# Router slot numbering: merged prefix-count matmuls and separate signals for positions and expert totals

A Trainium2 kernel in raw Bass, reviewed for correctness before it was run.

## The reference

~~~python
import math
import jax, jax.numpy as jnp
from jax import lax
import numpy as np
D_MODEL = 2048
BATCH = 1
SEQ = 256
DEPTH = 2
HEAD_DIM = 128
N_HEADS_SB = 4
N_HEADS_DIL = 4
D_SB = N_HEADS_SB * HEAD_DIM
D_DIL = N_HEADS_DIL * HEAD_DIM
D_MIX = D_SB + D_DIL
D_IN = 3 * D_MIX
DILATED_CONFIGS = ((128, 1), (512, 4), (2048, 16))
SB_BLOCK = 128
D_FF = 5632
D_FF_EXPERT = 1408
N_EXPERTS = 8
TOP_K = 2
ROPE_THETA = 10000.0
EPS = 1e-6
NEG_INF = -1e30
N_DENSE = (DEPTH + 1) // 2
N_MOE = DEPTH // 2
kernel_name = "hymba_stickbreak_dilated_moe_trunk"
def rmsnorm(x, g):
    x32 = x.astype(jnp.float32)
    y = x32 * lax.rsqrt(jnp.mean(x32 * x32, axis=-1, keepdims=True) + EPS)
    return (y * g.astype(jnp.float32)).astype(x.dtype)
def rope_tables(positions):
    inv = ROPE_THETA ** (-jnp.arange(0, HEAD_DIM, 2, dtype=jnp.float32) / HEAD_DIM)
    ang = positions.astype(jnp.float32)[..., None] * inv
    cos = jnp.concatenate([jnp.cos(ang), jnp.cos(ang)], -1)[:, :, None, :]
    sin = jnp.concatenate([jnp.sin(ang), jnp.sin(ang)], -1)[:, :, None, :]
    return cos, sin
def apply_rope(x, cos, sin):
    x32 = x.astype(jnp.float32)
    x1, x2 = jnp.split(x32, 2, axis=-1)
    rot = jnp.concatenate([-x2, x1], axis=-1)
    return (x32 * cos + rot * sin).astype(x.dtype)
def stick_breaking(q, k, v):
    B, S, H, dh = q.shape
    C = SB_BLOCK
    nb = S // C
    scale = 1.0 / math.sqrt(dh)
    qt = q.astype(jnp.float32).transpose(0, 2, 1, 3) * scale
    kt = k.astype(jnp.float32).transpose(0, 2, 1, 3)
    vt = v.astype(jnp.float32).transpose(0, 2, 1, 3)
    ar = jnp.arange(C)
    incl = (ar[:, None] >= ar[None, :]).astype(jnp.float32)
    strict = ar[:, None] > ar[None, :]
    outs = []
    for n in range(nb):
        qn = qt[:, :, n * C:(n + 1) * C]
        z_d = jnp.einsum('bhtd,bhsd->bhts', qn, kt[:, :, n * C:(n + 1) * C])
        sp_d = jnp.where(strict, jnp.log1p(jnp.exp(z_d)), 0.0)
        r_d = jnp.einsum('bhtj,js->bhts', sp_d, incl)
        a_d = jnp.where(strict, jnp.exp(z_d - r_d), 0.0)
        o = jnp.einsum('bhts,bhsd->bhtd', a_d, vt[:, :, n * C:(n + 1) * C])
        if n > 0:
            ko = kt[:, :, :n * C].reshape(B, H, n, C, dh)
            vo = vt[:, :, :n * C].reshape(B, H, n, C, dh)
            z_o = jnp.einsum('bhtd,bhcsd->bhtcs', qn, ko)
            sp_o = jnp.log1p(jnp.exp(z_o))
            r_o = jnp.einsum('bhtcj,js->bhtcs', sp_o, incl)
            tot = r_o[..., 0]
            later = lax.cumsum(tot, axis=3, reverse=True) - tot + r_d[..., :1]
            a_o = jnp.exp(z_o - r_o - later[..., None])
            o = o + jnp.einsum('bhtcs,bhcsd->bhtd', a_o, vo)
        outs.append(o)
    o = jnp.concatenate(outs, axis=2)
    return o.transpose(0, 2, 1, 3).reshape(B, S, H * dh).astype(q.dtype)
def dilated_branch(q, k, v, steps, dil):
    B, S, H, dh = q.shape
    span = steps * dil
    Sp = -(-S // span) * span
    pad = [(0, 0), (0, Sp - S), (0, 0), (0, 0)]
    L = Sp // dil
    nb = L // steps
    scale = 1.0 / math.sqrt(dh)
    def regroup(t):
        t = jnp.pad(t.astype(jnp.float32), pad)
        return t.reshape(B, L, dil, H, dh).transpose(0, 2, 1, 3, 4).reshape(B, dil, nb, steps, H, dh)
    def with_prev(t):
        prev = jnp.concatenate([jnp.zeros_like(t[:, :, :1]), t[:, :, :-1]], axis=2)
        return jnp.concatenate([prev, t], axis=3)
    qs = regroup(q)
    kk = with_prev(regroup(k))
    vv = with_prev(regroup(v))
    s = jnp.einsum('brnqhd,brnkhd->brnhqk', qs, kk) * scale
    qi = jnp.arange(steps)[:, None]
    ki = jnp.arange(2 * steps)[None, :]
    dist = qi + steps - ki
    band = (dist >= 0) & (dist <= steps)
    has_prev = (jnp.arange(nb)[:, None, None] > 0) | (ki[None] >= steps)
    mask = (band[None] & has_prev)[:, None]
    s = jnp.where(mask, s, NEG_INF)
    m = jnp.max(s, axis=-1, keepdims=True)
    p = jnp.exp(s - m)
    den = jnp.sum(p, axis=-1, keepdims=True)
    o = jnp.einsum('brnhqk,brnkhd->brnqhd', p / den, vv)
    lse = (m + jnp.log(den))[..., 0]
    o = o.reshape(B, dil, L, H, dh).transpose(0, 2, 1, 3, 4).reshape(B, Sp, H, dh)[:, :S]
    lse = lse.transpose(0, 1, 2, 4, 3).reshape(B, dil, L, H).transpose(0, 2, 1, 3).reshape(B, Sp, H)[:, :S]
    return o, lse
def dilated_attention(q, k, v):
    B, S, H, dh = q.shape
    outs, lses = [], []
    for window, dil in DILATED_CONFIGS:
        o, l = dilated_branch(q, k, v, window // dil, dil)
        outs.append(o)
        lses.append(l)
    alpha = jax.nn.softmax(jnp.stack(lses, 0), axis=0)
    o = jnp.einsum('gbsh,gbshd->bshd', alpha, jnp.stack(outs, 0))
    return o.reshape(B, S, H * dh).astype(q.dtype)
def mixer_layer(x, cos, sin, g_norm, w_in, q_norm_sb, k_norm_sb, q_norm_dil, k_norm_dil,
                g_out_sb, g_out_dil, w_out):
    B, S, _ = x.shape
    h = rmsnorm(x, g_norm) @ w_in
    qa, ka, va, qb, kb, vb = jnp.split(
        h, [D_SB, 2 * D_SB, 3 * D_SB, 3 * D_SB + D_DIL, 3 * D_SB + 2 * D_DIL], axis=-1)
    heads = lambda t: t.reshape(B, S, -1, HEAD_DIM)
    o_sb = stick_breaking(rmsnorm(heads(qa), q_norm_sb), rmsnorm(heads(ka), k_norm_sb),
                          heads(va))
    qb = apply_rope(rmsnorm(heads(qb), q_norm_dil), cos, sin)
    kb = apply_rope(rmsnorm(heads(kb), k_norm_dil), cos, sin)
    o_dil = dilated_attention(qb, kb, heads(vb))
    o = jnp.concatenate([rmsnorm(o_sb, g_out_sb), rmsnorm(o_dil, g_out_dil)], axis=-1)
    return x + o @ w_out
def swiglu(x, wg, wu, wd):
    return (jax.nn.silu(x @ wg) * (x @ wu)) @ wd
def moe(xn, w_router, wg, wu, wd):
    B, S, D = xn.shape
    t = xn.reshape(-1, D)
    logits = (t @ w_router).astype(jnp.float32)
    top_vals, top_idx = lax.top_k(logits, TOP_K)
    gates = jax.nn.softmax(top_vals, axis=-1)
    comb = jnp.einsum('nk,nke->ne', gates, jax.nn.one_hot(top_idx, N_EXPERTS, dtype=jnp.float32))
    y = jnp.zeros_like(t)
    for e in range(N_EXPERTS):
        y = y + comb[:, e:e + 1].astype(t.dtype) * swiglu(t, wg[e], wu[e], wd[e])
    return y.reshape(B, S, D)
def setup_inputs(seed: int = 0) -> dict:
    key = jax.random.key(seed)
    ks = jax.random.split(key, 20)
    f32 = jnp.float32
    nrm = lambda k, shape, fan_in: jax.random.normal(k, shape, f32) * fan_in ** -0.5
    gain = lambda k, shape: 1.0 + 0.02 * jax.random.normal(k, shape, f32)
    x = jax.random.normal(ks[0], (BATCH, SEQ, D_MODEL), f32)
    positions = jnp.broadcast_to(jnp.arange(SEQ, dtype=jnp.int32)[None, :], (BATCH, SEQ))
    return {
        "x": x,
        "positions": positions,
        "norm_mix": gain(ks[1], (DEPTH, D_MODEL)),
        "w_in": nrm(ks[2], (DEPTH, D_MODEL, D_IN), D_MODEL),
        "q_norm_sb": gain(ks[3], (DEPTH, HEAD_DIM)),
        "k_norm_sb": gain(ks[4], (DEPTH, HEAD_DIM)),
        "q_norm_dil": gain(ks[5], (DEPTH, HEAD_DIM)),
        "k_norm_dil": gain(ks[6], (DEPTH, HEAD_DIM)),
        "out_norm_sb": gain(ks[7], (DEPTH, D_SB)),
        "out_norm_dil": gain(ks[8], (DEPTH, D_DIL)),
        "w_out": nrm(ks[9], (DEPTH, D_MIX, D_MODEL), D_MIX),
        "norm_ffn": gain(ks[10], (DEPTH, D_MODEL)),
        "w_gate_dense": nrm(ks[11], (N_DENSE, D_MODEL, D_FF), D_MODEL),
        "w_up_dense": nrm(ks[12], (N_DENSE, D_MODEL, D_FF), D_MODEL),
        "w_down_dense": nrm(ks[13], (N_DENSE, D_FF, D_MODEL), D_FF),
        "w_router": nrm(ks[14], (N_MOE, D_MODEL, N_EXPERTS), D_MODEL),
        "w_gate_moe": nrm(ks[15], (N_MOE, N_EXPERTS, D_MODEL, D_FF_EXPERT), D_MODEL),
        "w_up_moe": nrm(ks[16], (N_MOE, N_EXPERTS, D_MODEL, D_FF_EXPERT), D_MODEL),
        "w_down_moe": nrm(ks[17], (N_MOE, N_EXPERTS, D_FF_EXPERT, D_MODEL), D_FF_EXPERT),
    }
def reference(x, positions, norm_mix, w_in, q_norm_sb, k_norm_sb, q_norm_dil, k_norm_dil,
              out_norm_sb, out_norm_dil, w_out, norm_ffn, w_gate_dense, w_up_dense, w_down_dense,
              w_router, w_gate_moe, w_up_moe, w_down_moe):
    cos, sin = rope_tables(positions)
    for i in range(DEPTH):
        x = mixer_layer(x, cos, sin, norm_mix[i], w_in[i], q_norm_sb[i], k_norm_sb[i],
                        q_norm_dil[i], k_norm_dil[i], out_norm_sb[i], out_norm_dil[i], w_out[i])
        xn = rmsnorm(x, norm_ffn[i])
        j = i // 2
        if i % 2 == 0:
            x = x + swiglu(xn, w_gate_dense[j], w_up_dense[j], w_down_dense[j])
        else:
            x = x + moe(xn, w_router[j], w_gate_moe[j], w_up_moe[j], w_down_moe[j])
    return x
_drawn_inputs = setup_inputs
def setup_inputs(seed=0):
    import zlib
    import numpy as np
    out = dict(_drawn_inputs(seed))
    spreads = {}
    factors = {'q_norm_sb': 4.029, 'k_norm_sb': 4.703, 'q_norm_dil': 2.816}
    for name, (base, spread) in spreads.items():
        noise = np.random.default_rng([zlib.crc32(name.encode()), seed]).standard_normal(out[name].shape)
        drawn = base * np.exp(spread * noise) if base else spread * noise
        out[name] = __import__('jax').numpy.asarray(drawn.astype(out[name].dtype))
    for name, factor in factors.items():
        out[name] = (out[name] * factor).astype(out[name].dtype)
    return out
~~~

## The kernel before

This version passed the check below.

Parts that the change does not touch are left out, as marked.

~~~python
from contextlib import ExitStack
import numpy as np
import concourse.bass as bass
from concourse import mybir
F32 = mybir.dt.float32
F32R = mybir.dt.float32r
I32 = mybir.dt.int32
ALU = mybir.AluOpType
ACT = mybir.ActivationFunctionType
AX = mybir.AxisListType
P = 128
SEQ = 256
TILES = SEQ // P
D = 2048
KD = D // P
HEADS = 4
DH = 128
D_MIX = 2 * HEADS * DH
D_IN = 3 * D_MIX
LAYERS = 2
N_EXP = 8
FE = 1408
FC = FE // P
DENSE_SLICES = 4
EPS = 1e-6
BIG = 1e30
EXP_OVERFLOW = 88.72283
SCALE = DH ** -0.5
ROPE_THETA = 10000.0
NB = 512
PW = 2 * NB
RING = 11
LEAD = 6
IN_BLOCKS, OUT_BLOCKS, DBLOCKS = D_IN // NB, D // NB, D // NB
IN_PIECES, OUT_PIECES = KD // 2, D_MIX // P // 2
QK_BLOCKS = (0, 1, 3, 4)
X_BLOCKS = TILES * (D // NB)
XT_RUNS = ((0, 2), (2, 4), (4, 8), (8, 16))
WARM = 28
ROOTS = 8
GAINS = 2 * KD + 2 * HEADS + 2
IN_ORDER = (0, 1, 3, 4, 2, 5)
MIX_PIECES = IN_BLOCKS * IN_PIECES + OUT_BLOCKS * OUT_PIECES
W_OUT0 = IN_BLOCKS * IN_PIECES
P_TURN_SB, P_Z, P_R = {18 + 4 * h: h for h in range(HEADS)}, {19 + 4 * h: h for h in range(HEADS)}, {22 + 4 * h: h for h in range(HEADS)}
P_TURN_DIL, P_S, P_WT = {37 + 2 * h: h for h in range(HEADS)}, {38 + 2 * h: h for h in range(HEADS)}, {42 + 2 * h: h for h in range(HEADS)}
P_O_SB, P_OT_SB, P_O_DIL, P_OT_DIL = {41: 0, 43: 1}, 45, 50, 52
P_XT = {59: 0, 61: 1, 63: 2}
A_TURN_SB, A_SOFT, A_EXP = ({k + 1: h for k, h in t.items()} for t in (P_TURN_SB, P_Z, {23 + 4 * h: h for h in range(HEADS)}))
A_TURN_DIL, A_SMAX, A_WT = ({k + 1: h for k, h in t.items()} for t in (P_TURN_DIL, {39 + 2 * h: h for h in range(HEADS)}, P_WT))
A_ROOT = {9: 0, 17: 1, 25: 2, 33: 3}
A_O_SB, A_SQ_SB, A_OT_SB, A_ROOT_SB = {42: 0, 44: 1}, 45, 46, 47
A_O_DIL, A_OT_DIL, A_SQ_DIL, A_ROOT_DIL = 51, 53, 54, 56
A_SQ_X, A_XT = {59: 0, 61: 1, 63: 2}, {60: 0, 62: 1}
V_SQ = {8: 0, 16: 1, 24: 2, 32: 3}
V_SCALE = {10: (0, (0, 1)), 18: (1, (0, 1)), 26: (2, (0,)), 27: (2, (1,)), 34: (3, (0,)), 35: (3, (1,))}
V_SP, V_AZ = {21 + 4 * h: h for h in range(HEADS)}, {23 + 4 * h: h for h in range(HEADS)}
V_SMAX, V_W = {39 + 2 * h: h for h in range(HEADS)}, {41 + 2 * h: h for h in range(HEADS)}
V_OT_SB, V_MS_SB, V_INV_SB = 46, 46, 48
V_OT_DIL, V_MS_DIL, V_INV_DIL = 53, 55, 57
V_ADD_SB, V_ADD_DIL = {50 + 2 * d: d for d in range(DBLOCKS)}, {58: 0, 60: 1, 62: 2}
V_XT = {60: 0, 62: 1}
T_ADD, T_SQ, T_PE, T_HIGH, T_LOW, T_MS, T_ROOT, T_INV = 0, 1, 1, 2, 2, 2, 3, 4
GU_BLOCKS = 6
GU_PIECES = 44
DN_PIECES = 22
SLICE_PIECES = GU_PIECES + DN_PIECES
GW = 256
# ... lines 69 to 84 left out
SLOTS = P
PASSES = SEQ // SLOTS
TWO_PI_PARTS = (6.28125, 0.0019350051879882812, 3.019916e-07)
ROUND = 12582912.0
NEXT_GU = SLICE_PIECES - 8
E_BLOCK_END = {7: 1, 15: 2, 23: 3, 31: 4, 35: 5, 65: 6}
E_DOWN0 = 36
E_DOWN_END = {E_DOWN0 + (FC * (d + 1) - 1) // 2: d for d in range(DBLOCKS)}
E_TURN = {3: 0, 11: 1, 19: 2, 27: 3, 34: 4, 37: 5}
E_GATHER = {42: 0, 45: 1, 48: 2, 51: 3}
E_SCATTER = {44: (0, 0), 46: (0, 1), 49: (1, 0), 50: (1, 1), 55: (2, 0), 56: (2, 1), 60: (3, 0), 61: (3, 1)}
E_SELT, E_SELT_LAST = {62: 0, 63: 1}, {13: 0, 15: 1}
E_SELECT, E_INDEX = 8, 12
E_BACK = {8: 0, 17: 1, 26: 2, 35: 3}
D_TURN = {10: 0, 18: 1, 26: 2, 34: 3, 42: 4, 45: 5}
# ... lines 100 to 112 left out
def trunk(nc, x, x_t, positions, gains, w_in, q_norm_dil, k_norm_dil, w_out, norm_ffn, ffn_dense, w_router, ffn_moe,
          inv_freq, out):
    FFN = [dict(), dict()]
    MIX = []
# ... lines 117 to 131 left out
    SC_EXPERT = DBLOCKS * TILES
    n_tp += 8
    n_high, n_silu, n_sc = n_tp, DENSE_SLICES * GU_BLOCKS * TILES, 0
    PASS = []
    for n_pass in range(PASSES):
        tp_more, high_more = (len(v) for v in expert_groups(True, n_pass))
        tp_last, high_last = (len(v) for v in expert_groups(False, n_pass))
        n_st = TILES if n_pass else 0
        PASS.append(dict(piece=n_piece, gu=n_gu, dn=n_dn, tp0=n_tp, tp=n_tp + KD // 4 + n_st, tp_more=tp_more,
# ... lines 141 to 148 left out
    with ExitStack() as ctx:
        def sb(name, shape, dt=F32, where=ctx):
            return where.enter_context(nc.sbuf_tensor(name, shape, dt))
        def sem(name):
            return ctx.enter_context(nc.semaphore(name))
        with ExitStack() as scratch:
            RAWS = sb("raw_pieces", [P, RING, PW], F32, scratch)
        WL = sb("w_low", [P, RING, PW], F32R)
        WH = sb("w_high", [P, RING, PW], F32R)
        X = sb("x_resid", [P, TILES, D])
        TOK = sb("token_major", [P, TILES * 3 * D_MIX])
        XTH = sb("xT_high", [P, KD, SEQ], F32R)
        XTL = sb("xT_low", [P, KD, SEQ], F32R)
        with ExitStack() as scratch:
            PRE = sb("heads_scratch", [P, 2 * FC * SEQ], F32, scratch)
        HTH = sb("hT_high", [P, FC, SEQ], F32R)
        HTL = sb("hT_low", [P, FC, SEQ], F32R)
        with ExitStack() as scratch:
            ATT = sb("mixer_scratch", [P, 4 * TILES * GW], F32, scratch)
        SG = sb("silu_gate", [P, 2 * TILES, GW])
        HB = sb("h_blocks", [P, 2, TILES, GW])
        ATW = sb("attention_weights", [P, 2 * HEADS, 3 * P])
        IDN = sb("identity", [P, P])
        INCL = sb("incl", [P, P])
        ONES = sb("ones", [P, P])
        NEGZ = sb("neg_not_strict", [P, P])
        KEEPZ = sb("keep_strict", [P, P])
        CNT = sb("branch_count", [P, 3 * P])
        NEGU = sb("neg_union", [P, 3 * P])
        SEL = sb("selection", [P, TILES, SLOTS])
        SELT = sb("selection_T", [P, SEQ], F32R)
        IOTA = sb("iota_slots", [P, SLOTS])
        COS = sb("rope_cos", [P, TILES, DH // 2])
        SIN = sb("rope_sin", [P, TILES, DH // 2])
        WRH = sb("router_high", [P, KD, N_EXP], F32R)
        WRL = sb("router_low", [P, KD, N_EXP], F32R)
        WR = sb("router", [P, KD * N_EXP])
        JUNK = sb("squares", [P, NB])
        GT = sb("gains_by_row", [P, LAYERS * GAINS])
        COMB = sb("expert_gates", [P, TILES, N_EXP])
        SMALL = sb("small", [P, 72])
        XN = TOK[:, 0:TILES * D].rearrange("p (t n) -> p t n", t=TILES)
        GAIN = TOK[:, TILES * D:TILES * D + D]
        XG = TOK[:, TILES * D:TILES * D + D]
        Y = ATW[:, :, :].rearrange("p h n -> p (h n)")[:, 0:D]
        QKV = TOK[:, :].rearrange("p (t n) -> p t n", t=TILES)
        XRAW = TOK[:, 0:KD * SEQ].rearrange("p (k n) -> p k n", k=KD)
# ... lines 196 to 199 left out
        QKT = [part(4 * P) for _ in range(2)]
        WD = [part(3 * P) for _ in range(2)]
        AZ, WDT = ([ATW[:, HEADS * kind + h, :] for h in range(HEADS)] for kind in range(2))
        at[0] = 0
        ROPE_C, ROPE_S = (part(2 * TILES * DH, PRE).rearrange("p (t q d) -> p t q d", t=TILES, q=2) for _ in range(2))
        DIL_G = part(2 * DH, PRE).rearrange("p (q d) -> p q d", q=2)
        SQ = part(TILES * NB, PRE).rearrange("p (t n) -> p t n", t=TILES)
        RT1, RT2 = part(HEADS * DH, PRE), part(HEADS * DH, PRE)
        SETUP = PRE[:, at[0]:]
        ZS, SPL, SP = ([part(3 * P, PRE) for _ in range(2)] for _ in range(3))
        ANG, TURN, RED = (SETUP[:, i * P:(i + 1) * P].rearrange("p (t d) -> p t d", t=TILES) for i in range(3))
        INV = SETUP[:, 3 * P:3 * P + DH // 2]
        POS_I = SETUP[:, 4 * P:4 * P + TILES].bitcast(I32)
        POS = SETUP[:, 4 * P + 4:4 * P + 4 + TILES]
        DIST = SETUP[:, 5 * P:8 * P].bitcast(I32)
        IOTA_I = SETUP[:, 17 * P:18 * P].bitcast(I32)
        DQ = SETUP[:, 8 * P:11 * P]
        DF, C1 = SETUP[:, 11 * P:14 * P], SETUP[:, 14 * P:17 * P]
        SS = SMALL[:, 0:2]
        RSTD = [SMALL[:, 2 + 2 * i:4 + 2 * i] for i in range(2 * LAYERS)]
        SSP = sb("block_square_sums", [P, TILES * DBLOCKS])
        O_SS, O_RSTD = SMALL[:, 10:14], SMALL[:, 14:18]
        HSS = SMALL[:, 18:50]
        MX, NMX, DEN = (SMALL[:, 50 + 4 * i:54 + 4 * i] for i in range(3))
        RDEN = SMALL[:, 62:70]
        G_MIX, G_FFN, G_OUT, G_Q, G_K = 0, KD, 2 * KD, 2 * KD + 8, 2 * KD + 9
        def gain(layer, i):
            return GT[:, GAINS * layer + i:GAINS * layer + i + 1]
        HSSR = sb("head_rstd", [P, 32])
        LG = sb("logits", [P, TILES, N_EXP])
        RK = sb("rank_terms", [P, 2, TILES, N_EXP, N_EXP])
        BEFORE = sb("earlier_expert", [P, N_EXP, N_EXP])
        R1 = sb("router_rows", [P, 4, TILES, N_EXP])
        CHOSEN = sb("chosen", [P, TILES, N_EXP])
        SLOT = sb("slot", [P, TILES, N_EXP])
        LGT = SEL[:, :, :].rearrange("p t s -> p (t s)")[0:N_EXP, :]
        FLAG = sb("another_pass", [P, 1], I32)
        TOKEN = sb("token_number", [P, TILES])
        TOKEN_I = sb("token_number_int", [P, TILES], I32)
        IDX = sb("slot_tokens", [P, 1], I32)
        ZERO = sb("zero_row", [P, D // P])
        NSIN = sb("negative_sin", [P, TILES, DH // 2])
        VAL = sb("slot_values", [P, TILES, 3, N_EXP])
        VCUR = sb("slot_values_next", [P, TILES, 3])
        PLACE_I = sb("slot_number_int", [P, 1], I32)
        PLACE = sb("slot_number", [P, 4])
        GN, GC = sb("slot_gates_next", [P, 1]), sb("slot_gates", [P, 1])
        RN, RC = sb("result_rows_next", [P, 1], I32), sb("result_rows", [P, 1], I32)
        ROWS = nc.dram_tensor("xn_rows", (SEQ + 1, D), F32, kind="Internal").ap()
        RESULTS = [nc.dram_tensor(f"residual_rows{d}", (SEQ + SLOTS, NB), F32, kind="Internal").ap() for d in range(DBLOCKS)]
        YH = [HTH[:, 4 * i:4 * i + 4, P:2 * P] for i in range(2)]
        YL = [HTL[:, 4 * i:4 * i + 4, P:2 * P] for i in range(2)]
        def bank(name):
            return ctx.enter_context(nc.psum_tensor(name, [P, 512], F32))
        G = [bank("main0"), bank("main1")]
        DN = [bank("main2"), bank("main3")]
        PAIR = [G, DN]
        U = [bank("spread0"), bank("spread1")]
        TP = [bank("transpose0"), bank("transpose1")]
# ... lines 259 to 271 left out
        xt_in = [sem(f"xt_in{r}") for r in range(len(XT_RUNS))]
        xt_high, xt_low = sem("xt_high"), sem("xt_low")
        half_high, half_low = sem("half_high"), sem("half_low")
        gains_in = sem("gains_in")
        idn_done = sem("identity_done")
        rstd_done = sem("rstd_done")
        den_done = sem("den_done")
        wr_in = sem("router_weights_in")
        small_in = sem("small_in")
        gain_in = sem("gain_in")
        const_done = sem("const_done")
        tables_done = sem("tables_done")
        masks_done = sem("masks_done")
        pool_chain = sem("pool_chain")
        dve_chain = sem("dve_chain")
        act_chain = sem("act_chain")
        rope_red = sem("rope_reduced")
        ropetab_done = sem("rope_tables_done")
        sq_done = sem("sq_done")
        xg_done = sem("xg_done")
        ms_done = sem("mean_square_done")
        root_done = sem("root_done")
        xn_done = sem("xn_done")
        dilg_in = sem("dilg_in")
        rope_done = sem("rope_done")
        sbg_done = sem("sbg_done")
        qk_t = sem("qk_transposed")
        qk_ev = sem("qk_evacuated")
        z_ready, z_copied, spl_done = sem("z_ready"), sem("z_copied"), sem("spl_done")
        sp_done, r_ready, az_done, a_done = sem("sp_done"), sem("r_ready"), sem("az_done"), sem("a_done")
        osb_ready, osb_done = sem("osb_ready"), sem("osb_done")
        s_ready, s_max, e_done = sem("s_ready"), sem("s_max"), sem("e_done")
        w_done, wt_ready, wt_done = sem("w_done"), sem("wt_ready"), sem("wt_done")
        odil_ready, odil_done = sem("odil_ready"), sem("odil_done")
        osq_done = sem("osq_done")
        wr_high, wr_done = sem("wr_high"), sem("wr_done")
        lgt_ready, lgt_done = sem("lgt_ready"), sem("lgt_done")
        lg_ready, lg_done, pexp_done, comb_done = sem("lg_ready"), sem("lg_done"), sem("pexp_done"), sem("comb_done")
        chosen_done, pos_ready = sem("chosen_done"), sem("pos_ready")
        flag_done = sem("flag_done")
        zero_set, rows_stored = sem("zero_set"), sem("rows_stored")
        token_iota, token_done = sem("token_iota"), sem("token_done")
        idx_ready, idx_done, xg_in = sem("idx_ready"), sem("idx_done"), sem("xg_in")
        val_done, cur_done, place_done = sem("val_done"), sem("cur_done"), sem("place_done")
        x_out, y_out = sem("residual_stored"), [sem(f"y_out{d}") for d in range(DBLOCKS)]
        back_in = [sem(f"back_in{d}") for d in range(DBLOCKS)]
        sel_done = sem("sel_done")
        y_high = sem("y_high")
        stored = sem("stored")
        block = ctx.enter_context(nc.Block())
        @block.sync
        def _(sp):
            def load(src, piece, shift=None):
                if shift is not None:
                    sp.wait_ge(used, shift * SLICE_PIECES + (piece - RING + 1))
                elif piece >= RING:
                    sp.wait_ge(used, piece - RING + 1)
                sp.dma_start(RAWS[:, piece % RING, :], src).then_inc(raw_full[piece % RING], 16)
            def stream_slices(w, n, piece0):
                with sp.Fori(0, n) as e:
                    for i in range(SLICE_PIECES):
                        load(w[bass.ds(e, 1), i].rearrange("o p n -> (o p) n"), piece0 + i, e)
            def load_mixer(layer, i):
                if i < W_OUT0:
                    c, j = divmod(i, IN_PIECES)
                    src = w_in[layer, IN_ORDER[c], j]
                else:
                    kind, d, j = (i - W_OUT0) // 8, (i - W_OUT0) % 8 // 2, i % 2
                    src = w_out[layer, d, 2 * kind + j]
                load(src, MIX[layer]["piece"] + i)
            sp.dma_start(GT[:, :], gains).then_inc(gains_in, 16)
            for r, pieces in enumerate(((0,), (1,), (2, 3), range(4, RING))):
                k0, k1 = XT_RUNS[r]
                sp.dma_start(XRAW[:, k0:k1, :], x_t[:, k0:k1, :]).then_inc(xt_in[r], 16)
                for i in pieces:
                    load_mixer(0, i)
            for d in range(DBLOCKS):
# ... lines 349 to 369 left out
        def _(pool):
# ... lines 371 to 419 left out
            pool.affine_select(out=IDN[:, :], in_=IDN[:, :], compare_op=ALU.not_equal, fill=1.0, base=0,
                               pattern=[[-1, P]], channel_multiplier=1).then_inc(idn_done, 1)
            link(pool.memset(ONES[:, :], 1.0))
            link(pool.affine_select(out=INCL[:, :], in_=ONES[:, :], compare_op=ALU.is_ge, fill=0.0, base=0,
                                    pattern=[[-1, P]], channel_multiplier=1))
            link(pool.affine_select(out=KEEPZ[:, :], in_=ONES[:, :], compare_op=ALU.is_gt, fill=0.0, base=0,
                                    pattern=[[1, P]], channel_multiplier=-1))
            link(pool.memset(NEGZ[:, :], 0.0))
# ... lines 428 to 499 left out
        def _(pe):
            def three(out_ap, left, ls, right, rs, first, last):
                (lh, ll), (rh, rl) = left, right
                pe.matmul(out_ap, lh[ls], rh[rs], start=first, stop=False)
                pe.matmul(out_ap, lh[ls], rl[rs], start=False, stop=False)
                return pe.matmul(out_ap, ll[ls], rh[rs], start=False, stop=last)
            def both_tiles(banks, act, k, slot, lo, width, first, last):
                for t in range(TILES):
# ... lines 508 to 523 left out
            def mixer(layer):
# ... lines 525 to 538 left out
                def scores(h):
# ... lines 540 to 545 left out
                    qs, ks = QKT[h % 2][:, 0:2 * P], QKT[h % 2][:, 2 * P:4 * P]
                    pe.matmul(U[0][:, 0:2 * P], ks[:, 0:P], qs, start=True, stop=True)
                    pe.matmul(U[0][:, 2 * P:3 * P], ks[:, P:2 * P], qs[:, P:2 * P], start=True, stop=True).then_inc(z_ready, 1)
                def suffix_sums(h):
                    n, b = n0 + h, h % 2
# ... lines 551 to 553 left out
                    if h == 0 and layer:
                        pe.wait_ge(wt_done, n)
                    pe.matmul(U[1][:, 0:2 * P], INCL[:, :], SP[b][:, 0:2 * P], start=True, stop=False)
                    pe.matmul(U[1][:, P:2 * P], ONES[:, :], SP[b][:, 2 * P:3 * P], start=False, stop=True)
                    pe.matmul(U[1][:, 2 * P:3 * P], INCL[:, :], SP[b][:, 2 * P:3 * P], start=True, stop=True).then_inc(r_ready, 1)
                def dil_scores(h):
                    n = n0 + h
# ... lines 561 to 565 left out
                    qd, kd = QKT[h % 2][:, 0:2 * P], QKT[h % 2][:, 2 * P:4 * P]
                    pe.matmul(U[0][:, 0:P], qd[:, 0:P], kd[:, 0:P], start=True, stop=True)
                    pe.matmul(U[0][:, P:3 * P], qd[:, P:2 * P], kd, start=True, stop=True).then_inc(s_ready, 1)
                def weights_transposed(h):
                    n, b = n0 + h, h % 2
# ... lines 571 to 578 left out
                def values(kind, w, p, bnk, ready):
                    for hh in range(2):
                        a = w[2 * p + hh]
                        v = 3 * HEADS * DH * kind + 2 * HEADS * DH + (2 * p + hh) * DH
                        lo, hi = slice(hh * P, (hh + 1) * P), slice((2 + hh) * P, (3 + hh) * P)
                        pe.matmul(bnk[:, lo], a[:, 0:P], QKV[:, 0, v:v + DH], start=True, stop=True)
                        pe.matmul(bnk[:, hi], a[:, P:2 * P], QKV[:, 0, v:v + DH], start=True, stop=False)
                        ins = pe.matmul(bnk[:, hi], a[:, 2 * P:3 * P], QKV[:, 1, v:v + DH], start=False, stop=True)
                    ins.then_inc(ready, 1)
                def o_group(kind, g):
# ... lines 589 to 597 left out
                for i in range(MIX_PIECES):
# ... lines 599 to 671 left out
                    if i in P_XT:
                        d = P_XT[i]
                        x_block(f["tp_x"], d, m["dn"] + TILES * (OUT_BLOCKS + d + 1))
            def ffn_slice(e, first=False, last=False):
                f = FFN[0]
                def h_transposes(b):
# ... lines 678 to 710 left out
                            ins = both_tiles(PAIR[d % 2], (HTH, HTL), k, n % RING, lo, NB, k == 0, k == FC - 1)
                    ins.then_inc(used, 1)
                    if first and i == T_PE:
                        x_block(f["tp_x"], DBLOCKS - 1, f["dn"])
                    if i in D_TURN:
                        h_transposes(D_TURN[i])
                    if last and i in x_next:
                        x_block(MIX[1]["tp_x"], x_next[i], e * (DBLOCKS * TILES) + (f["dn"] + TILES * (x_next[i] + 1)))
            pe.wait_ge(idn_done, 1)
            for _ in range(WARM):
                pe.transpose(TP[0][:, 0:P], IDN[:, :], IDN[:, :])
            mixer(0)
            ffn_slice(0, first=True)
            with pe.Fori(1, DENSE_SLICES - 1) as e:
                ffn_slice(e)
            ffn_slice(DENSE_SLICES - 1, last=True)
            mixer(1)
            def router(k):
                ks = (slice(None), k, slice(None))
                if k % 2 == 0:
                    pe.wait_ge(tp_free, FFN[1]["tp_x"] + k // 2 + 1)
                return three(U[0][0:N_EXP, 0:SEQ], (WRH, WRL), ks, (XTH, XTL), ks, k == 0, k == KD - 1)
            pe.wait_ge(wr_done, 1)
            pe.wait_ge(s_max, HEADS * LAYERS)
            for k in range(8):
                router(k)
            x_block(FFN[1]["tp_x"], DBLOCKS - 1, FFN[1]["dn"])
            for k in range(8, KD):
                ins = router(k)
            ins.then_inc(lgt_ready, 1)
            pe.wait_ge(lgt_done, 1)
            pe.wait_ge(wt_done, HEADS * LAYERS)
            for t in range(TILES):
                ins = pe.transpose(U[1][:, t * N_EXP:(t + 1) * N_EXP], LGT[:, t * P:(t + 1) * P],
                                   IDN[0:N_EXP, 0:N_EXP])
            ins.then_inc(lg_ready, 1)
            pe.wait_ge(lg_done, 1)
            pe.wait_ge(chosen_done, 1)
            pe.matmul(U[1][:, 0:N_EXP], KEEPZ[:, :], CHOSEN[:, 0, :], start=True, stop=True)
            pe.matmul(U[1][:, N_EXP:2 * N_EXP], ONES[:, :], CHOSEN[:, 0, :], start=True, stop=False)
            pe.matmul(U[1][:, N_EXP:2 * N_EXP], KEEPZ[:, :], CHOSEN[:, 1, :], start=False, stop=True)
            pe.matmul(U[1][:, 2 * N_EXP:3 * N_EXP], ONES[:, :], CHOSEN[:, 0, :], start=True, stop=False)
            pe.matmul(U[1][:, 2 * N_EXP:3 * N_EXP], ONES[:, :], CHOSEN[:, 1, :], start=False, stop=True).then_inc(pos_ready, 1)
            def moe_pass(n_pass):
                s = PASS[n_pass]
                def piece_products(bnk, act, k, slot, lo, width, first, last):
                    return three(bnk[:, 0:width], act, (slice(None), k, slice(0, SLOTS)), (WH, WL),
                                 (slice(None), slot, slice(lo, lo + width)), first, last)
                def gate_up(e, i):
                    b, first, units = gu_piece(i % SLICE_PIECES)
                    n = s["piece"] + i
                    if first:
                        pe.wait_ge(gu_free, e * GU_BLOCKS + (s["gu"] + b + GU_BLOCKS * (i // SLICE_PIECES) - 1))
                    pe.wait_ge(low_done, e * SLICE_PIECES + (n + 1))
                    for k, lo in units:
                        ins = piece_products(G[b % 2], (XTH, XTL), k, n % RING, lo, 2 * gu_width(b), k == 0, k == KD - 1)
                    ins.then_inc(used, 1)
                def down(e, p):
                    n = s["piece"] + GU_PIECES + p
                    pe.wait_ge(low_done, e * SLICE_PIECES + (n + 1))
                    for d, k, lo in dn_units(p):
                        if k == 0:
                            pe.wait_ge(dn_free, e * DBLOCKS + (s["dn"] + d - 1))
                        ins = piece_products(DN[d % 2], (HTH, HTL), k, n % RING, lo, NB, k == 0, k == FC - 1)
                    ins.then_inc(used, 1)
                def gather(count, k, q):
                    pe.wait_ge(tp_free, count - 1)
                    for i in range(4):
                        c = 4 * q + i
                        for t in range(TILES):
                            ins = pe.matmul(TP[k % 2][:, i * P:(i + 1) * P], XN[:, t, c * P:(c + 1) * P],
                                            SEL[:, t, :], start=t == 0, stop=t == TILES - 1)
                    ins.then_inc(tp_ready, 1)
                def slot_values():
                    for t in range(TILES):
                        ins = pe.matmul(U[0][:, 0:3], SEL[:, t, :], VCUR[:, t, :], start=t == 0, stop=t == TILES - 1)
                    ins.then_inc(idx_ready, 1)
                def gathered(e, count, k, q):
                    if q == 0:
                        pe.wait_ge(xg_in, e * 16 + 16)
                    pe.wait_ge(tp_free, count - 1)
# ... lines 792 to 798 left out
                def scatter(e, d, t):
# ... lines 800 to 805 left out
                    rows, bnk = SELT[:, t * P:(t + 1) * P], U[t][:, :]
                    pe.matmul(bnk, rows, YH[d % 2], start=True, stop=False)
                    pe.matmul(bnk, rows, YL[d % 2], start=False, stop=True).then_inc(sc_ready, 1)
                def expert(e, more):
                    tp, _ = expert_groups(more, n_pass)
# ... lines 811 to 868 left out
                with pe.Fori(0, N_EXP - 1) as e:
                    expert(e, True)
                expert(N_EXP - 1, False)
            moe_pass(0)
            pe.wait_ge(flag_done, 1)
# ... lines 874 to 876 left out
        def _(act):
# ... lines 878 to 912 left out
            def mixer(layer):
# ... lines 914 to 973 left out
                for i in range(MIX_PIECES):
# ... lines 975 to 1056 left out
                    if i in A_XT:
                        for g in range(2):
                            x_high(layer, G_FFN, f["tp_x"], 2 * A_XT[i] + g)
            def ffn_slice(e, first=False, last=False):
                f = FFN[0]
                ends = {gu_end(b) - 1: b for b in range(GU_BLOCKS)}
# ... lines 1063 to 1095 left out
            mixer(0)
            ffn_slice(0, first=True)
            with act.Fori(1, DENSE_SLICES - 1) as e:
                ffn_slice(e)
            ffn_slice(DENSE_SLICES - 1, last=True)
            act.wait_ge(wr_in, 16)
            act.activation(WRH[:, :, :], WR[:, :].rearrange("p (k e) -> p k e", k=KD), ACT.Copy).then_inc(wr_high, 1)
# ... lines 1103 to 1120 left out
            def moe_pass(n_pass):
# ... lines 1122 to 1133 left out
                def expert(e, more):
                    tp, _ = expert_groups(more, n_pass)
                    TP_MORE = s["tp_more"]
# ... lines 1137 to 1166 left out
                for j in range(8):
                    ahead(0, j, True)
                silu(0, 0)
                with act.Fori(0, N_EXP - 1) as e:
                    expert(e, True)
                expert(N_EXP - 1, False)
            moe_pass(0)
            act.wait_ge(flag_done, 1)
# ... lines 1175 to 1177 left out
        def _(dve):
# ... lines 1179 to 1212 left out
            def mixer(layer):
# ... lines 1214 to 1252 left out
                def log_terms(h):
# ... lines 1254 to 1257 left out
                    link(dve.tensor_tensor(SP[b], SP[b], AZ[h], ALU.add))
                    dve.tensor_tensor(SP[b][:, 0:P], SP[b][:, 0:P], KEEPZ[:, :], ALU.mult)
                    dve.tensor_tensor(SP[b][:, 2 * P:3 * P], SP[b][:, 2 * P:3 * P], KEEPZ[:, :], ALU.mult).then_inc(sp_done, 1)
                def log_weights(h):
                    n, b = n0 + h, h % 2
# ... lines 1263 to 1370 left out
            def times_gain(d):
# ... lines 1372 to 1375 left out
                for t in range(TILES):
                    dve.tensor_tensor(XN[:, t, cols], X[:, t, cols], GAIN[:, cols], ALU.mult).then_inc(xg_done, 1)
            def ffn_slice(e, first=False, last=False):
                f = FFN[0]
                ends = {gu_end(b) - 1: b for b in range(GU_BLOCKS)}
# ... lines 1381 to 1418 left out
            mixer(0)
            ffn_slice(0, first=True)
            with dve.Fori(1, DENSE_SLICES - 1) as e:
                ffn_slice(e)
            ffn_slice(DENSE_SLICES - 1, last=True)
            dve.wait_ge(wr_high, 1)
            dve.tensor_tensor(WRL[:, :, :], WR[:, :].rearrange("p (k e) -> p k e", k=KD), WRH[:, :, :],
                              ALU.subtract).then_inc(wr_done, 1)
            mixer(1)
            f = FFN[1]
            add_out(1, 1, DBLOCKS - 1)
            x_low(1, G_FFN, f["tp_x"], 4)
            x_low(1, G_FFN, f["tp_x"], 5)
            times_gain(DBLOCKS - 1)
            x_low(1, G_FFN, f["tp_x"], 6)
            x_low(1, G_FFN, f["tp_x"], 7)
            x_mean_squares(3)
            x_inverse(3)
            dve.wait_ge(rstd_done, 4)
            dve.wait_ge(lgt_ready, 1)
            dve.tensor_copy(LGT, U[0][0:N_EXP, 0:SEQ]).then_inc(lgt_done, 1)
            dve.wait_ge(lg_ready, 1)
            dve.tensor_tensor(LG[:, :, :], U[1][:, 0:TILES * N_EXP].rearrange("p (t e) -> p t e", t=TILES),
                              RSTD[3].unsqueeze(2).to_broadcast([P, TILES, N_EXP]), ALU.mult).then_inc(lg_done, 1)
            dve.wait_ge(lg_done, 1)
            dve.wait_ge(const_done, 1)
            sel, rank = R1[:, 3, :, :], R1[:, 2, :, :]
            each = [P, TILES, N_EXP, N_EXP]
            mine = LG[:, :, :].unsqueeze(3).to_broadcast(each)
            other = LG[:, :, :].unsqueeze(2).to_broadcast(each)
            link(dve.tensor_tensor(RK[:, 1], mine, other, ALU.is_equal))
            dve.tensor_tensor(RK[:, 0], mine, other, ALU.is_lt)
            link(dve.tensor_tensor(RK[:, 1], RK[:, 1], BEFORE[:, :, :].unsqueeze(1).to_broadcast(each), ALU.mult))
            link(dve.tensor_tensor(RK[:, 0], RK[:, 0], RK[:, 1], ALU.add))
            link(dve.tensor_reduce(rank, RK[:, 0], AX.X, ALU.add))
            dve.tensor_scalar(CHOSEN[:, :, :], rank, 1.5, None, ALU.is_lt).then_inc(chosen_done, 1)
            link(dve.tensor_reduce(MX[:, 0:TILES], LG[:, :, :], AX.X, ALU.max))
            dve.tensor_tensor(R1[:, 1, :, :], LG[:, :, :], MX[:, 0:TILES].unsqueeze(2).to_broadcast([P, TILES, N_EXP]),
                              ALU.subtract).then_inc(lg_done, 1)
            dve.wait_ge(chosen_done, 1)
            dve.wait_ge(pos_ready, 1)
            pos = U[1][:, 0:TILES * N_EXP].rearrange("p (t e) -> p t e", t=TILES)
            link(dve.scalar_tensor_tensor(out=SLOT[:, :, :], in0=pos, scalar=1.0, in1=CHOSEN[:, :, :],
                                          op0=ALU.add, op1=ALU.mult))
            def overflow():
                link(dve.tensor_reduce(DEN[:, 0:1], U[1][:, 2 * N_EXP:3 * N_EXP], AX.X, ALU.max))
                dve.tensor_scalar(FLAG[:, :], DEN[:, 0:1], SLOTS + 0.5, None, ALU.is_gt).then_inc(flag_done, 1)
            def gates():
                dve.wait_ge(pexp_done, 1)
                link(dve.tensor_tensor(sel, CHOSEN[:, :, :], R1[:, 0, :, :], ALU.mult))
                link(dve.tensor_reduce(MX[:, 0:TILES], sel, AX.X, ALU.add))
                link(dve.reciprocal(MX[:, 0:TILES], MX[:, 0:TILES]))
                for t in range(TILES):
                    link(dve.tensor_scalar(COMB[:, t, :], sel[:, t, :], MX[:, t:t + 1], None, ALU.mult))
            def moe_pass(n_pass):
                s = PASS[n_pass]
                def ahead(e, i, more):
                    if more or i + LEAD < SLICE_PIECES:
                        low(s["piece"] + i + LEAD, e)
                def select(expert_index):
                    for t in range(TILES):
                        ins = dve.tensor_scalar(SEL[:, t, :], IOTA[:, :], SLOT[:, t, expert_index], None, ALU.is_equal)
                    ins.then_inc(sel_done, 1)
                def gathered_low(high_count, k, q):
                    dve.wait_ge(tp_high, high_count + 1)
                    dst = (slice(None), slice(4 * q, 4 * q + 4), slice(0, SLOTS))
                    dve.tensor_tensor(XTL[dst], TP[k % 2][:, :].rearrange("p (c n) -> p c n", c=4), XTH[dst],
                                      ALU.subtract).then_inc(tp_free, 1)
                def selection_transposed(count, k, t):
                    dve.wait_ge(tp_ready, count + 1)
                    dve.tensor_copy(SELT[:, t * P:(t + 1) * P], TP[k % 2][:, 0:P]).then_inc(tp_free, 1)
                def low_of_down(e, d):
                    if n_pass:
                        dve.wait_ge(y_high, e * DBLOCKS + (DBLOCKS + d + 1))
                    else:
                        dve.wait_ge(y_high, d + 1)
                    dve.tensor_tensor(YL[d % 2], DN[d % 2][:, :].rearrange("p (c n) -> p c n", n=P), YH[d % 2],
                                      ALU.subtract).then_inc(dn_free, 1)
                def scattered(e, d, t, more):
                    if n_pass:
                        dve.wait_ge(sc_ready, e * SC_EXPERT + (s["sc"] + TILES * d + t + 1))
                    else:
                        dve.wait_ge(sc_ready, s["sc"] + TILES * d + t + 1)
                        dve.wait_ge(back_in[d], 16)
# ... lines 1503 to 1573 left out
                for j in range(8):
                    ahead(0, j, True)
                if n_pass:
                    for t in range(TILES):
# ... lines 1578 to 1581 left out
                with dve.Fori(0, N_EXP - 1) as e:
                    expert(e, True)
                expert(N_EXP - 1, False)
            dve.sem_inc(sc_free, 2)
            moe_pass(0)
# ... lines 1587 to 1605 left out
def kernel(**inputs):
# ... lines 1607 to 1626 left out
    }
    nc = _bacc.Bacc("TRN2", target_bir_lowering=False, num_devices=1, dynamic_dma_scratch_size=4096)
    arrays, args = {}, {}
    for name, v in laid.items():
        v = np.ascontiguousarray(v)
        arrays[f"in_{name}"] = v
        args[name] = nc.dram_tensor(f"in_{name}", v.shape, mybir.dt.from_np(v.dtype), kind="ExternalInput").ap()
    args["out"] = nc.dram_tensor("out_x", (SEQ, D), F32, kind="ExternalOutput").ap()
# ... lines 1635 to 1638 left out
~~~

## The change

After the router has chosen two experts per token, TensorE counts the earlier tokens of each expert, and VectorE turns the counts into slot numbers. The change computes both token tiles' prefix counts with one 16-column matmul and adds tile 0's totals onto tile 1's columns, so positions take two matmuls instead of three. Positions are announced through `pos_ready` as soon as they are complete. The expert totals, needed only by the overflow flag, get their own semaphore `counts_ready`, so VectorE can start on the slots earlier.

~~~diff
--- before.py
+++ after.py
@@ -306,9 +306,9 @@
         osq_done = sem("osq_done")
         wr_high, wr_done = sem("wr_high"), sem("wr_done")
         lgt_ready, lgt_done = sem("lgt_ready"), sem("lgt_done")
         lg_ready, lg_done, pexp_done, comb_done = sem("lg_ready"), sem("lg_done"), sem("pexp_done"), sem("comb_done")
-        chosen_done, pos_ready = sem("chosen_done"), sem("pos_ready")
+        chosen_done, pos_ready, counts_ready = sem("chosen_done"), sem("pos_ready"), sem("counts_ready")
         flag_done = sem("flag_done")
         zero_set, rows_stored = sem("zero_set"), sem("rows_stored")
         token_iota, token_done = sem("token_iota"), sem("token_done")
         idx_ready, idx_done, xg_in = sem("idx_ready"), sem("idx_done"), sem("xg_in")
@@ -745,13 +745,13 @@
                                    IDN[0:N_EXP, 0:N_EXP])
             ins.then_inc(lg_ready, 1)
             pe.wait_ge(lg_done, 1)
             pe.wait_ge(chosen_done, 1)
-            pe.matmul(U[1][:, 0:N_EXP], KEEPZ[:, :], CHOSEN[:, 0, :], start=True, stop=True)
-            pe.matmul(U[1][:, N_EXP:2 * N_EXP], ONES[:, :], CHOSEN[:, 0, :], start=True, stop=False)
-            pe.matmul(U[1][:, N_EXP:2 * N_EXP], KEEPZ[:, :], CHOSEN[:, 1, :], start=False, stop=True)
+            own = U[1][:, 0:TILES * N_EXP]
+            pe.matmul(own, KEEPZ[:, :], CHOSEN[:, :, :].rearrange("p t e -> p (t e)"), start=True, stop=False)
+            pe.matmul(own[:, N_EXP:], ONES[:, :], CHOSEN[:, 0, :], start=False, stop=True).then_inc(pos_ready, 1)
             pe.matmul(U[1][:, 2 * N_EXP:3 * N_EXP], ONES[:, :], CHOSEN[:, 0, :], start=True, stop=False)
-            pe.matmul(U[1][:, 2 * N_EXP:3 * N_EXP], ONES[:, :], CHOSEN[:, 1, :], start=False, stop=True).then_inc(pos_ready, 1)
+            pe.matmul(U[1][:, 2 * N_EXP:3 * N_EXP], ONES[:, :], CHOSEN[:, 1, :], start=False, stop=True).then_inc(counts_ready, 1)
             def moe_pass(n_pass):
                 s = PASS[n_pass]
                 def piece_products(bnk, act, k, slot, lo, width, first, last):
                     return three(bnk[:, 0:width], act, (slice(None), k, slice(0, SLOTS)), (WH, WL),
@@ -1460,8 +1460,9 @@
             pos = U[1][:, 0:TILES * N_EXP].rearrange("p (t e) -> p t e", t=TILES)
             link(dve.scalar_tensor_tensor(out=SLOT[:, :, :], in0=pos, scalar=1.0, in1=CHOSEN[:, :, :],
                                           op0=ALU.add, op1=ALU.mult))
             def overflow():
+                dve.wait_ge(counts_ready, 1)
                 link(dve.tensor_reduce(DEN[:, 0:1], U[1][:, 2 * N_EXP:3 * N_EXP], AX.X, ALU.max))
                 dve.tensor_scalar(FLAG[:, :], DEN[:, 0:1], SLOTS + 0.5, None, ALU.is_gt).then_inc(flag_done, 1)
             def gates():
                 dve.wait_ge(pexp_done, 1)
~~~

## The check

The check is the build for the chip, then a run in the instruction-level simulator with its race detector on. The run must end, and the outputs must be finite and agree with the reference within bounds. The ways it can end:

A. it passes
B. a data race: two accesses to the same memory (SBUF, PSUM or DRAM) that nothing orders, a PSUM bank conflict among them
C. a semaphore race: a wait that different increments can meet, or an increment or clear that is not ordered with a wait and can change what the wait sees
D. deadlock or hang: instructions wait on each other for ever, whether the build finds the cycle, the simulator stops, or the run times out
E. NaN or inf turns up in an output or on the way
F. wrong values: finite, but they differ from the reference by more than the check allows
G. a read of memory that was never written or still holds another tile's data, or an access out of bounds
H. the build refuses the kernel: no space, an operand or instruction that the hardware rules do not allow, or a check of the builder such as low-precision accumulation
I. the chip stops the program with an error

## The review, before the run

**PSUM bank `U[1]`, the riskiest place.** `U[1]` is one `[P, 512]` float32 tensor, which is 2 KiB per partition and exactly one bank. Positions occupy columns 0 to 15 and totals occupy columns 16 to 23. All of them span 128 partitions, so they share every quadrant.

Before the change, `pos_ready` sat on the last of five matmuls into the bank. VectorE therefore read only after TensorE had finished with it.

Now `pos_ready` sits on the second of four matmuls: `pe.matmul(own[:, N_EXP:], ONES[:, :], CHOSEN[:, 0, :], start=False, stop=True).then_inc(pos_ready, 1)`. TensorE then goes straight on to two more matmuls into `U[1][:, 2 * N_EXP:3 * N_EXP]`, with no wait in between.

VectorE passes `dve.wait_ge(pos_ready, 1)` and issues the `scalar_tensor_tensor` whose `in0=pos` is `U[1][:, 0:TILES * N_EXP]`. The new `dve.wait_ge(counts_ready, 1)` stands inside `overflow()`, whose only visible PSUM read is the later one of the totals. Nothing orders the `pos` read against the two totals matmuls.

The bytes are disjoint, but the bank and quadrants are the same. The Trainium skill's PSUM page says a TensorE write and a VectorE read there must not coincide, even at disjoint columns, and that guarding must be by bank and quadrant rather than by address.

The overlap is also likely in time. VectorE's work after `chosen_done` is one small reduction and one subtraction, while TensorE runs two float32 matmuls with full 128-column stationary operands. VectorE is then probably already waiting at `pos_ready`, and its read starts while the totals are being written. Letting VectorE start before the totals finish is the whole effect of the split signal.

The visible older code hands over whole banks. `z_ready`, `s_ready`, `r_ready` and `lg_ready` are all attached to the last write into their bank. The new hand-over departs from that.

**Accumulation bits.** The first matmul starts a group over columns 0 to 15, and the second adds onto columns 8 to 15 with `start=False`. TensorE issues them in order with no other start in the bank between them, so tile 1 gets its own prefix plus tile 0's total. The later `start=True` for the totals clears the bank's bits but not its data, and positions get no further accumulation. `suffix_sums` already opens a wide group and closes it on a sub-range. Safe.

**Values.** `KEEPZ` gives the strict prefix within each tile, and `ONES` times tile 0 gives the carry. These are small integers, exact in float32. Column order `(t e)` matches the `pos` rearrangement. Safe.

**Shapes.** `CHOSEN` is `[P, TILES, N_EXP]` and contiguous, so it flattens to 16 columns. Slicing an access pattern again has precedent in `qs[:, P:2 * P]`. Safe.

**Earlier use of the bank.** TensorE waits for `lg_done` and `chosen_done` before overwriting the logits that VectorE read from `U[1]`. This is unchanged and safe.

**Semaphore counts.** `pos_ready` and `counts_ready` each get one increment outside any loop, and each visible wait is for 1. The totals matmuls wait on nothing that VectorE produces after `pos_ready`, so `overflow()` cannot deadlock. One more semaphore is unlikely to exhaust the 256 on the core, of which some are reserved.

**Later reuse of the bank.** The totals read in `overflow()` is now ordered by `counts_ready`. Its order against later scatters into `U[1]` is the same as in the passing version.

**Least trust.** The `pos` read of `U[1]` against the totals matmuls in the same bank. A detector that compares only byte ranges would let it through, which is the main way this version could pass.

Chances: A 0.15, B 0.77, C 0.02, D 0.01, E 0.01, F 0.01, G 0.01, H 0.01, I 0.01.

Forecast: B.

## The result

The version failed with a data race.

~~~text
PsumBankConflict: PSUM bank conflict (core 0): DVE READ(spread1) and the earlier PE WRITE(spread1) both use PSUM bank 5, partitions 0-31, and nothing orders them: the earlier instruction is PE instruction #5386 and engine DVE is only synchronized with PE instructions through #5384. Two engines may not access one 2048-byte PSUM bank within the same 32-partition quadrant at the same time, reads included and whether or not their bytes overlap (here partitions 0-127 on PE and 0-127 on DVE): the bank is one single-ported RAM per partition and the hardware does not arbitrate. On trn2 the NEFF runs to completion and NRT reports TRAINIUM_NC_ERROR_TYPE_PSUM_COLLISION (NRT_EXEC_COMPLETED_WITH_ERR, code 1004), a colliding read can return corrupted data and a colliding Activation or DVE write is mostly dropped; measured for every pairing of a PE write, an Activation read or write and a DVE read or write in one block, clean across quadrants and across banks. Order the two with a semaphore wait, or put them on different banks. (neuron-cc's scheduler fences such pairs, in a pass concourse does not run; Tile serializes the accesses to each PSUM bank.)
Prior Instruction I-7699 :  PE Matmult out=[dt.float32@spread1_set+16:[[512, 128], [1, 8]]] in=[dt.float32@chosen_set+8:[[16, 128], [1, 8]], dt.float32@ones_set:[[128, 128], [1, 128]]] start_tensor_calc=False stop_tensor_calc=True tile_size=(128, 128) tile_position=(0, 0)  update:S[counts_ready]++1
Current Instruction I-14284 : DVE TensorScalarPtr wait:S[pos_ready]>=1 out=[dt.float32@slot_set:[[16, 128], [1, 16]]] in=[dt.float32@spread1_set:[[512, 128], [1, 16]], 1, dt.float32@chosen_set:[[16, 128], [1, 16]]] op0=AluOpType.add reverse0=False op1=AluOpType.mult reverse1=False apply_transpose=False is_tensor_scalar_addr=False is_scalar_tensor_tensor=True is_tensor_tensor_scan=False negate_second_output=False  update:S[dve_chain]++1
~~~

## The repair

A later version passed the same check. Against the failing version:

~~~diff
--- before.py
+++ after.py
@@ -31,18 +31,19 @@
 PW = 2 * NB
 RING = 11
 LEAD = 6
 IN_BLOCKS, OUT_BLOCKS, DBLOCKS = D_IN // NB, D // NB, D // NB
 IN_PIECES, OUT_PIECES = KD // 2, D_MIX // P // 2
 QK_BLOCKS = (0, 1, 3, 4)
 X_BLOCKS = TILES * (D // NB)
 XT_RUNS = ((0, 2), (2, 4), (4, 8), (8, 16))
 WARM = 28
+BUSY_RANKS, BUSY_SLOTS = 18, 8
 ROOTS = 8
 GAINS = 2 * KD + 2 * HEADS + 2
 IN_ORDER = (0, 1, 3, 4, 2, 5)
 MIX_PIECES = IN_BLOCKS * IN_PIECES + OUT_BLOCKS * OUT_PIECES
 W_OUT0 = IN_BLOCKS * IN_PIECES
 P_TURN_SB, P_Z, P_R = {18 + 4 * h: h for h in range(HEADS)}, {19 + 4 * h: h for h in range(HEADS)}, {22 + 4 * h: h for h in range(HEADS)}
 P_TURN_DIL, P_S, P_WT = {37 + 2 * h: h for h in range(HEADS)}, {38 + 2 * h: h for h in range(HEADS)}, {42 + 2 * h: h for h in range(HEADS)}
 P_O_SB, P_OT_SB, P_O_DIL, P_OT_DIL = {41: 0, 43: 1}, 45, 50, 52
 P_XT = {59: 0, 61: 1, 63: 2}
@@ -719,18 +720,22 @@
             pe.wait_ge(idn_done, 1)
             for _ in range(WARM):
                 pe.transpose(TP[0][:, 0:P], IDN[:, :], IDN[:, :])
             mixer(0)
             ffn_slice(0, first=True)
             with pe.Fori(1, DENSE_SLICES - 1) as e:
                 ffn_slice(e)
             ffn_slice(DENSE_SLICES - 1, last=True)
             mixer(1)
+            def keep_busy(n):
+                for _ in range(n):
+                    ins = pe.transpose(U[0][:, P:2 * P], IDN[:, :], IDN[:, :])
+                return ins
             def router(k):
                 ks = (slice(None), k, slice(None))
                 if k % 2 == 0:
                     pe.wait_ge(tp_free, FFN[1]["tp_x"] + k // 2 + 1)
                 return three(U[0][0:N_EXP, 0:SEQ], (WRH, WRL), ks, (XTH, XTL), ks, k == 0, k == KD - 1)
             pe.wait_ge(wr_done, 1)
             pe.wait_ge(s_max, HEADS * LAYERS)
             for k in range(8):
                 router(k)
@@ -738,25 +743,27 @@
             for k in range(8, KD):
                 ins = router(k)
             ins.then_inc(lgt_ready, 1)
             pe.wait_ge(lgt_done, 1)
             pe.wait_ge(wt_done, HEADS * LAYERS)
             for t in range(TILES):
                 ins = pe.transpose(U[1][:, t * N_EXP:(t + 1) * N_EXP], LGT[:, t * P:(t + 1) * P],
                                    IDN[0:N_EXP, 0:N_EXP])
             ins.then_inc(lg_ready, 1)
+            keep_busy(BUSY_RANKS)
             pe.wait_ge(lg_done, 1)
             pe.wait_ge(chosen_done, 1)
             own = U[1][:, 0:TILES * N_EXP]
             pe.matmul(own, KEEPZ[:, :], CHOSEN[:, :, :].rearrange("p t e -> p (t e)"), start=True, stop=False)
             pe.matmul(own[:, N_EXP:], ONES[:, :], CHOSEN[:, 0, :], start=False, stop=True).then_inc(pos_ready, 1)
-            pe.matmul(U[1][:, 2 * N_EXP:3 * N_EXP], ONES[:, :], CHOSEN[:, 0, :], start=True, stop=False)
-            pe.matmul(U[1][:, 2 * N_EXP:3 * N_EXP], ONES[:, :], CHOSEN[:, 1, :], start=False, stop=True).then_inc(counts_ready, 1)
+            pe.matmul(U[0][:, 0:N_EXP], ONES[:, :], CHOSEN[:, 0, :], start=True, stop=False)
+            pe.matmul(U[0][:, 0:N_EXP], ONES[:, :], CHOSEN[:, 1, :], start=False, stop=True)
+            keep_busy(BUSY_SLOTS).then_inc(counts_ready, 1)
             def moe_pass(n_pass):
                 s = PASS[n_pass]
                 def piece_products(bnk, act, k, slot, lo, width, first, last):
                     return three(bnk[:, 0:width], act, (slice(None), k, slice(0, SLOTS)), (WH, WL),
                                  (slice(None), slot, slice(lo, lo + width)), first, last)
                 def gate_up(e, i):
                     b, first, units = gu_piece(i % SLICE_PIECES)
                     n = s["piece"] + i
                     if first:
@@ -1456,19 +1463,19 @@
             dve.tensor_tensor(R1[:, 1, :, :], LG[:, :, :], MX[:, 0:TILES].unsqueeze(2).to_broadcast([P, TILES, N_EXP]),
                               ALU.subtract).then_inc(lg_done, 1)
             dve.wait_ge(chosen_done, 1)
             dve.wait_ge(pos_ready, 1)
             pos = U[1][:, 0:TILES * N_EXP].rearrange("p (t e) -> p t e", t=TILES)
             link(dve.scalar_tensor_tensor(out=SLOT[:, :, :], in0=pos, scalar=1.0, in1=CHOSEN[:, :, :],
                                           op0=ALU.add, op1=ALU.mult))
             def overflow():
                 dve.wait_ge(counts_ready, 1)
-                link(dve.tensor_reduce(DEN[:, 0:1], U[1][:, 2 * N_EXP:3 * N_EXP], AX.X, ALU.max))
+                link(dve.tensor_reduce(DEN[:, 0:1], U[0][:, 0:N_EXP], AX.X, ALU.max))
                 dve.tensor_scalar(FLAG[:, :], DEN[:, 0:1], SLOTS + 0.5, None, ALU.is_gt).then_inc(flag_done, 1)
             def gates():
                 dve.wait_ge(pexp_done, 1)
                 link(dve.tensor_tensor(sel, CHOSEN[:, :, :], R1[:, 0, :, :], ALU.mult))
                 link(dve.tensor_reduce(MX[:, 0:TILES], sel, AX.X, ALU.add))
                 link(dve.reciprocal(MX[:, 0:TILES], MX[:, 0:TILES]))
                 for t in range(TILES):
                     link(dve.tensor_scalar(COMB[:, t, :], sel[:, t, :], MX[:, t:t + 1], None, ALU.mult))
             def moe_pass(n_pass):
~~~

## Which parts matter

Each of these was run through the same check:

- only the part of the repair at lines 40 to 40 (from `ROOTS = 8`) of the failing version: failed with a data race, as before
- only the part of the repair at lines 728 to 728 (from `def router(k):`) of the failing version: failed with a data race, as before
- only the part of the repair at lines 1465 to 1465 (from `link(dve.tensor_reduce(DEN[:, 0:1], U[1][:, 2 * N_EXP:3 * N_EXP], AX.X`) of the failing version: failed with a data race, as before
- the repair without its part at lines 747 to 747 (from `pe.wait_ge(lg_done, 1)`) of the failing version: passed the check
- the repair without its part at lines 752 to 753 (from `pe.matmul(U[1][:, 2 * N_EXP:3 * N_EXP], ONES[:, :], CHOSEN[:, 0, :], s`) of the failing version: failed with a data race, as before
- the repair without its part at lines 1465 to 1465 (from `link(dve.tensor_reduce(DEN[:, 0:1], U[1][:, 2 * N_EXP:3 * N_EXP], AX.X`) of the failing version: passed the check

## Why

**The fault.** `U[1]` is `spread1`: `[P, 512]` float32, one whole PSUM bank, which the message calls bank 5. The new code announces the positions on the second of four matmuls into that bank: `pe.matmul(own[:, N_EXP:], ONES[:, :], CHOSEN[:, 0, :], start=False, stop=True).then_inc(pos_ready, 1)`. The two totals matmuls into `U[1][:, 2 * N_EXP:3 * N_EXP]` follow with no wait between.

`dve.wait_ge(pos_ready, 1)` is VectorE's last wait on TensorE before its `scalar_tensor_tensor` reads `pos`, columns 0 to 15 of the same bank. From then on nothing orders that read against the totals writes.

**How the message fits.** It names the DVE read of `spread1_set:[[512, 128], [1, 16]]`, waiting for `S[pos_ready]>=1`. The PE write is `spread1_set+16:[[512, 128], [1, 8]]`, from `chosen_set+8`, updating `counts_ready`; that is the second totals matmul. DVE is synchronized with PE only through #5384, and this write is #5386. Counting back through the four matmuls, #5384 is the one carrying `pos_ready` and #5385 the first totals matmul, equally unordered.

The bytes are disjoint. The checker objects because both sides use one bank and the same partitions. The added `dve.wait_ge(counts_ready, 1)` sits inside `overflow()`, so it orders the totals read but not the `pos` read.

Before the change, `pos_ready` was on the last of five matmuls, so the whole bank was quiet when VectorE read it.

**What the repair does.** The part at lines 752 to 753 sends the totals to `U[0][:, 0:N_EXP]`, another bank. No PE write to `U[1]` is then left unordered beside the `pos` read. Without this part the race stays, so it is the cure, and it is a real one: it keeps the early start and removes the shared bank.

That part also moves `counts_ready` to the last transpose of `keep_busy(BUSY_SLOTS)`. Those transposes write `U[0][:, P:2 * P]`, the same bank as the totals. Had the increment stayed on the last totals matmul, they would have followed it, and `counts_ready` alone would not have ordered them against the totals read (not run).

Using `U[0]` is itself safe against the earlier logits read, because TensorE has already passed `pe.wait_ge(lgt_done, 1)`.

**The other parts.** The constants at line 40 and the helper at line 728 change nothing alone; both runs failed as before. They are needed because lines 747 and 752 to 753 use their names. `keep_busy(BUSY_RANKS)` at line 747 has nothing to do with the fault; the repair passed without it. Moving the totals to `U[0]` with no busy transposes at all should cure it too (not run).

The part at line 1465, which makes `overflow()` read `U[0]`, does not cure the race alone, and the repair passed without it. It must still be kept. Without it, `overflow()` takes its maximum from `U[1]` columns 16 to 23, where this code no longer puts totals. Those columns hold older data: `suffix_sums` writes `U[1]` up to column 383. The check did not notice this, and the evidence does not say what value `FLAG` took.

Putting `pos_ready` back on the last totals matmul would also order the pair, at the cost of the early start (not run).

The merged position matmuls stay in the repaired version, which passes, so no run puts their values in doubt. The message shows a missing order, not that the two accesses overlapped in simulated time.

## On a chip

Yes, if the accesses meet in time: the Trainium skill's PSUM page reports that a TensorE write and a VectorE access in one bank and quadrant raise `PSUM_COLLISION` (status 1004) even at disjoint columns, and that colliding reads mostly return wrong data, which here could be wrong slot numbers. The totals matmuls follow the signal directly, so a meeting is plausible, but no chip run of this kernel is shown.

## The review in hindsight

The review was right and named the exact pair. The deciding step was to list the four matmuls into `U[1]` at this point and find two of them issued after the increment of `pos_ready` with no wait between. It then compared by bank and quadrant instead of by column. It also saw that the wait for `counts_ready` stands inside `overflow()`, after the `pos` read.

One step rests on less than it sounds: "its read starts while the totals are being written". That is a guess about timing, worded as probable. The tool's message calls the PE write the earlier one and reports that nothing orders the two, not that they met in time, so the verdict did not need the guess.

## What to carry to other kernels

When a signal is moved to an earlier instruction so that a consumer can start sooner, list what the producer still writes after it into the same PSUM bank and quadrants. Disjoint columns do not help; move the later writes to another bank, and check that bank's own readers and later writers in the same way, or keep the signal on the last of those writes to the bank. When a result moves to another bank, move its reader as well: a run that passes with the reader left behind does not show that the reader sees the right data.
